# A change to a kernel

A Trainium2 kernel in raw Bass. Each change is traced through the code before it is run; then its result is given, and at the end why.

## The inputs

From the reference program:

~~~python
D_MODEL = 1024
BATCH = 1
SEQ = 256
DEPTH = 2
N_A_LAYERS = DEPTH // 2
N_B_LAYERS = DEPTH - N_A_LAYERS
GLA_HEADS = 4
GLA_KEY_DIM = D_MODEL // 2
GLA_VAL_DIM = D_MODEL
GLA_HK = GLA_KEY_DIM // GLA_HEADS
GLA_HV = GLA_VAL_DIM // GLA_HEADS
GLA_GATE_RANK = 16
GLA_GATE_NORM = 16.0
GLA_CHUNK = 64
A_PROJ = 2 * GLA_KEY_DIM + 2 * GLA_VAL_DIM + GLA_GATE_RANK
SWA_HEAD_DIM = 64
SWA_Q_HEADS = D_MODEL // SWA_HEAD_DIM
SWA_GROUP = 8
SWA_KV_HEADS = SWA_Q_HEADS // SWA_GROUP
WINDOW = 128
BLOCK = 128
KV_PROJ = 2 * SWA_KV_HEADS * SWA_HEAD_DIM
REL_BUCKETS = 32
REL_MAX_DIST = 128
D_FF = 4 * D_MODEL
EPS = 1e-6
NEG = -1e30
DEPTH_2 = 1
GRID_W = 64
HEAD_DIM_A = 128
N_Q_HEADS_A = 8
N_KV_HEADS_A = 2
ROPE_THETA = 10000.0
Q_BLOCK = 128
HEAD_DIM_B = 64
N_HEADS_PER_DIL = 4
DIL_PAIRS = ((128, 1), (512, 4), (2048, 16))
N_HEADS_B = N_HEADS_PER_DIL * len(DIL_PAIRS)
BAND_BLOCK = 64
N_REL_BUCKETS = 32
REL_MAX_DIST_2 = 1024
D_FF_2 = 4 * D_MODEL
D_PLE = 256
NORM_EPS = 1e-6
def setup_inputs(seed=0):
    out = dict(first_inputs(seed))
    for name, value in second_inputs(seed + 1).items():
        if name != "x":
            out[name + "_2"] = value
    return out
def setup_inputs(seed=0):
    import zlib
    import numpy as np
    out = dict(_drawn_inputs(seed))
    spreads = {}
    factors = {'a_onorm': 5.153,
     'kv_norm': 8.0,
     'b_sinks': 6.324,
     'ln_mlp': 3.58,
     'ln_final': 2.669,
     'norm_mix_g_2': 4.493,
     'b_gate_2': 8.0,
     'q_norm_g_2': 8.0,
     'k_norm_g_2': 8.0,
     'norm_ple_g_2': 62.84,
     'norm_mlp_g_2': 3.688}
    for name, (base, spread) in spreads.items():
        noise = np.random.default_rng([zlib.crc32(name.encode()), seed]).standard_normal(out[name].shape)
        drawn = base * np.exp(spread * noise) if base else spread * noise
        out[name] = __import__('jax').numpy.asarray(drawn.astype(out[name].dtype))
    for name, factor in factors.items():
        out[name] = (out[name] * factor).astype(out[name].dtype)
    return out
~~~

## The kernel

This version passes the check below. Parts that the changes do not touch are left out, as marked.

~~~python
from contextlib import ExitStack
import concourse.bass as bass
from concourse import mybir
import numpy as np
ALU = mybir.AluOpType
ACT = mybir.ActivationFunctionType
F32 = mybir.dt.float32
F32R = mybir.dt.float32r
I32 = mybir.dt.int32
AX = mybir.AxisListType.X
T, D, FF = 256, 1024, 4096
EPS = 1e-6
# ... lines 13 to 15 left out
    def then_inc(self, *a):
        return self
# ... lines 18 to 22 left out
class Marks:
    def __init__(self, nc, ctx, banks):
        self.nc, self.ctx, self.banks = nc, ctx, banks
        self.sems, self.value, self.tile, self.blocks = {}, {}, {}, []
# ... lines 27 to 29 left out
        self.n, self.used, self.held, self.met, self.before = {}, {}, {}, {}, {}
# ... lines 31 to 34 left out
    def up(self, name, key=0, step=1):
        self.n[name] = self.n.get(name, 0) + step
        self.value[name, key] = (name, self.n[name])
        return self.sem(name), step
    def up_dma(self, name, key=0):
        return self.up("d_" + name, key, 16)
    def at(self, name, key=0):
        if not self.counted:
            return self.value.get((name, key), (name, 0))
        return self.value[name, key]
    def dma(self, name, key=0):
        return self.at("d_" + name, key)
    def due(self, who, *events):
        for name, v in events:
            if v and self.met.get((who, name), 0) < v:
                self.met[who, name] = v
                yield self.sem(name), v
    def take(self, tile, *ns):
        if not self.counted:
            self.before[tile] = [self.held[n] for n in ns if n in self.held]
            self.used[ns[0]] = self.used.get(ns[0], 0) + 1
            self.tile[tile] = ns[0], self.used[ns[0]], self.before[tile]
            for n in ns:
                self.held[n] = tile
        return self.banks[:, ns[0], :]
    def bank(self, tile):
        return self.banks[:, self.tile[tile][0] if tile in self.tile else 0, :]
# ... lines 62 to 70 left out
    def filled(self, tile):
        return self.sem("ps%d_full" % self.tile[tile][0]), 1
    def emptied(self, tile):
        return self.sem("ps%d_read" % (self.tile[tile][0] if tile in self.tile else 0)), 1
    def full(self, tile):
        b, n, _ = self.tile.get(tile, (0, 0, 0))
        return "ps%d_full" % b, n
    def empty(self, tile):
        b, n, _ = self.tile.get(tile, (0, 0, 0))
        return "ps%d_read" % b, n
# ... lines 81 to 96 left out
        self.S, self.A = S, A
        M, RR, xs = S["M"], S["RR"], S["xs"]
        self.M, self.x, self.xs, self.G, self.RB, self.st = M, S["x"], xs, S["G"], S["RB"], S["st"]
        self.ident, self.raw, self.hi, self.lo = S["ident"], S["raw"], S["hi"], S["lo"]
# ... lines 101 to 104 left out
        self.hT, self.yT = (self.hT2[:, :, 0:T], self.hT2[:, :, T:2 * T]), parts(4096)
# ... lines 106 to 114 left out
        self.V = M[:, 8192:10240].rearrange("p (c n) -> p c n", c=2)
# ... lines 116 to 138 left out
        self.SG = M[:, 6144:8192].rearrange("p (c n) -> p c n", c=2)
# ... lines 140 to 166 left out
LAST = [(0, 0, 512), (1, 0, 512), (0, 512, 1024), (1, 512, 768), (1, 768, 1024)]
GAIN = {0: 0, 1: 16, 2: 8, 3: 24, 4: 76, 5: 48, 6: 56}
def x_ready(K, s, c, n):
    if s == 0:
        return K.dma("x%d" % n)
    if s in (1, 5):
        return K.empty(("pa" if s == 1 else "po", 512 * n, c))
    if s == 3:
        return K.empty(("pr", n, c))
    return K.empty(("dn", {2: 0, 4: 1, 6: 2}[s], n, c))
# ... lines 177 to 180 left out
def tensor_program(pe, K, V):
    A, x, ident = V.A, V.x, V.ident
    hT, yT, uT, oB = V.hT, V.yT, V.uT, V.oB
    turn = {"misc": 0, "acc": 0, "block": 0}
    count = {"qk": 0}
    def misc():
        turn["misc"] += 1
        return 4 + (turn["misc"] - 1) % 4
# ... lines 189 to 195 left out
    def due(*events):
        return K.due("pe", *events)
    def take(tile, *banks):
        b = K.take(tile, *banks)
        for w in due(*K.vacant(tile)):
            pe.wait_ge(*w)
        return b
    def mm(out, lhsT, rhs, start, stop):
        return pe.matmul(out, lhsT, rhs, start=start, stop=stop, skip_group_check=True)
    def tr(out, in_):
        n = in_.shape[0]
        return pe.transpose(out, in_, ident[0:n, 0:n])
# ... lines 208 to 214 left out
    def stand_high(out, j, hi, cols, xT, ks, ready, first):
        for k in ks:
            await_(K.at("w_hi", (0, k // 2) if j == 0 and k < 4 else j), ready(k))
# ... lines 218 to 224 left out
    def weights_stand(out, j, hi, lo, cols, xT, ks, ready, first, last):
        stand_high(out, j, hi, cols, xT, ks, ready, first)
        return stand_low(out, j, lo, cols, xT, ks, last)
    def k_tiles(part):
        return [part[:, k, :] for k in range(part.shape[1])]
    def weights_move(out, j, hi, lo, cols, xT, tok, ks, k0, ready, first, last):
        for k in ks:
            await_(K.at("w_hi", j), ready(k))
# ... lines 233 to 243 left out
        hi = V.hi[:, j % NS, 0:kt * n].rearrange("p (k n) -> p k n", k=kt)
        lo = V.lo[:, j % NS, 0:kt * n].rearrange("p (k n) -> p k n", k=kt)
        return j, hi, lo
    def gemm_a(name, w, c0, n, xT, ready, hook=None, after=None):
        kt = xT[0].shape[1]
        for f in range(0, n, 256):
# ... lines 250 to 271 left out
            t.then_inc(*K.filled(tile))
# ... lines 273 to 276 left out
    def gemm_up(name, w, c0, n, ready, hook=None):
        def part(b, i, j, hi, lo, ks):
            for k in ks:
                await_(K.at("w_hi", j), ready(k))
# ... lines 281 to 286 left out
        for f in range(0, n, 256):
# ... lines 288 to 298 left out
            if not hook:
                t.then_inc(*K.filled(tile))
                K.value["w_used", j] = K.full(tile)
                yield
        for tile, b, j, hi, lo in blocks if hook else []:
            for i in range(2):
                t = part(b, i, j, hi, lo, range(4, 8))
            t.then_inc(*K.filled(tile))
            K.value["w_used", j] = K.full(tile)
            yield
    def gemm_b(name, w, c0, n, xT, ready, pairs=None, short=()):
        xT = xT if isinstance(xT[0], list) else [k_tiles(part) for part in xT]
        kt = len(xT[0])
        for f in range(0, n, 512):
# ... lines 313 to 316 left out
            for k0 in range(0, kt, per):
                j, hi, lo = block(w[k0 * 128:(k0 + per) * 128, c0 + f:c0 + f + m], per, m)
                for c in range(2):
# ... lines 320 to 323 left out
                    t = weights_move(bank[c][:, 0:mc], j, hi, lo, slice(0, mc), xT, slice(c * 128, c * 128 + 128),
                                     range(k0, k0 + per), k0, ready, k0 == 0, k0 + per == kt)
                    if k0 + per == kt:
                        t.then_inc(*K.filled(tile))
                    if c == 0:
                        yield
                if k0 + per == kt:
                    K.value["w_used", j] = K.full(tile)
                else:
                    t.then_inc(*K.up("w_used", j))
                yield
    def last_use(name, key):
        K.value[name, key] = K.at("w_used", turn["block"] - 1)
    def norm_turn(s, k2):
        tile = ("nt", s, k2)
        b = take(tile, 2 * (k2 - 2) if s in (0, 1, 2, 3, 5) and k2 > 1 else 4 + k2 if s == 2 else misc())
        for j in range(2):
            k = 2 * k2 + j
            for c in range(2):
                for w in due(K.dma("id"), x_ready(K, s, c, k // 4)):
                    pe.wait_ge(*w)
                t = tr(b[:, j * 256 + c * 128:j * 256 + c * 128 + 128], x[:, c, k * 128:k * 128 + 128])
        t.then_inc(*K.filled(tile))
    def norm_early(s):
        norm_turn(s, 0)
        norm_turn(s, 1)
    def norm_rest(s):
# ... lines 351 to 356 stand in the diff
        b = take(tile, misc())
        for w in due(K.at("dg", s), K.at("ones")):
            pe.wait_ge(*w)
        mm(b[:, 0:256], V.S["ones"][:, :], V.S["dg"][:, :, :].rearrange("p c t -> p (c t)"), True, True).then_inc(
            *K.filled(tile))
    def turn_parts(name, src, half, ready):
        for i in range(2):
            k2 = 4 * half + 2 * i
            tile = (name, half, i)
            b = take(tile, misc())
            for w in due(ready):
                pe.wait_ge(*w)
            for j in range(2):
                for c in range(2):
                    t = tr(b[:, j * 256 + c * 128:j * 256 + c * 128 + 128],
                           src[:, c, (k2 + j) * 128:(k2 + j) * 128 + 128])
            t.then_inc(*K.filled(tile))
# ... lines 374 to 381 left out
    def mlp(l, up, down, s, after):
# ... lines 383 to 400 left out
        def last_chunk(c4):
# ... lines 402 to 405 left out
            for n, c in ((0, 0), (0, 1), (1, 0), (1, 1)):
# ... lines 407 to 414 left out
                t.then_inc(*K.filled(("dn", l, n, c)))
            K.value["w_used", blocks[1][0]] = K.full(("dn", l, 1, 1))
# ... lines 417 to 425 left out
    def spin(n):
        for w in due(K.at("ones")):
# ... lines 428 to 440 stand in the diff
    kdt, kt_, qt, VV, AT, ST = V.kdt, V.kt, V.qt, V.V, V.AT, V.ST
    def after_qk(f):
# ... lines 443 to 445 left out
    g = gemm_a(("qk",), W, 0, 1024, hT, h_ready(0), lambda: norm_rest(0), after_qk)
    for _ in range(4):
        next(g)
    run_all((gemm_a(("glr",), W, 3072, 16, hT, h_ready(0)), 1))
    tile = ("g", 1)
    b = take(tile, misc())
    for w in due(K.dma("g16", 6)):
        pe.wait_ge(*w)
    tr(b[:, 0:60], V.M[0:60, 15000:15128]).then_inc(*K.filled(tile))
    tabs, sel = V.S["tabs"], V.S["sel"]
    def line(i):
# ... lines 457 to 465 left out
        t.then_inc(*K.filled(tile))
    def gates():
        for h2 in range(2):
# ... lines 469 to 475 left out
            t.then_inc(*K.filled(tile))
# ... lines 477 to 486 left out
    def attn_gla():
        for h2 in range(2):
# ... lines 489 to 497 left out
            t.then_inc(*K.filled(tile))
            yield
            tile = ("at", h2)
# ... lines 501 to 508 left out
            t.then_inc(*K.filled(tile))
            yield
        v_ready = [K.empty(("v", f, c)) for f in (0, 512) for c in range(2)]
        def states(h2, *chunks):
# ... lines 513 to 515 left out
            for j in range(2):
                h = 2 * h2 + j
                for c, b in zip(chunks, banks_):
# ... lines 519 to 522 left out
                    if j == 1:
                        t.then_inc(*K.filled(("gs", c, h2)))
# ... lines 525 to 531 left out
        for c2 in range(2):
            for h2 in range(2):
# ... lines 534 to 546 left out
                t.then_inc(*K.filled(tile))
# ... lines 548 to 568 left out
    turn_parts("to", V.O, 0, K.at("gated", 0))
    run_all((gg, 1))
    last_use("hT_free", 1)
    project("pa", A["a_w_out"][0], 1, "to", lambda: turn_parts("to", V.O, 1, K.at("gated", 1)))
    mlp(0, A["w_up"][0], A["w_down"][0], 1, 2)
    last_use("mlp_end", 0)
    kvT, oT = yT, yT
    jq, hq, lq = block(A["b_w_q"][0][:, 0:256], 8, 256)
# ... lines 577 to 593 stand in the diff
    t.then_inc(*K.filled(("q2",)))
    K.value["w_used", jq] = K.full(("q2",))
    rows_scale(2)
    kv_part(0, range(4, 8)).then_inc(*K.filled(("kk",)))
    kv_part(1, range(4, 8)).then_inc(*K.filled(("vt",)))
    K.value["w_used", jk] = K.full(("vt",))
    def q_ready(p):
        return K.empty(("q2",) if p < 2 else ("q", p))
    def scores(p):
# ... lines 603 to 606 left out
        for w in due(q_ready(p), K.empty(("kk",))):
# ... lines 608 to 612 left out
        t.then_inc(*K.filled(tile))
    def turned(p):
# ... lines 615 to 623 left out
        t.then_inc(*K.filled(tile))
    def values(p):
# ... lines 626 to 639 left out
        t.then_inc(*K.filled(tile))
    def v_turned():
# ... lines 642 to 646 left out
        t.then_inc(*K.filled(("kv",)))
# ... lines 648 to 660 left out
    def q_products():
        for f in (256, 512, 768):
            j, hi, lo = block(A["b_w_q"][0][:, f:f + 256], 8, 256)
            for i in range(2):
# ... lines 665 to 667 left out
                t.then_inc(*K.filled(tile))
                yield
            K.value["w_used", j] = K.full(tile)
    def projection():
        w, o_parts = A["b_w_out"][0], [k_tiles(part) for part in oT]
        for k0, n in ((0, 0), (0, 1), (4, 0), (4, 1)):
            j, hi, lo = block(w[k0 * 128:k0 * 128 + 512, 512 * n:512 * n + 512], 4, 512)
            for c in range(2):
# ... lines 676 to 682 left out
                if k0:
                    t.then_inc(*K.filled(tile))
# ... lines 685 to 875 left out
    t.then_inc(*K.filled(("pT",)))
# ... lines 877 to 882 left out
    for f in (0, 512):
        bs = acc_pair()
        tiles = [(("pg", i), take(("pg", i), misc() if i == 4 else bs[LAST[i][0]])) + LAST[i]
                 for i in range(5) if LAST[i][1] // 512 * 512 == f]
        for k0 in (0, 4):
            j, hi, lo = block(A["w_ple_gate_2"][0][k0 * 128:k0 * 128 + 512, f:f + 512], 4, 512)
            for tile, b, c, n0, n1 in tiles:
                t = weights_move(b[:, 0:n1 - n0], j, hi, lo, slice(n0 - f, n1 - f), h_parts, slice(c * 128, c * 128 + 128),
                                 range(k0, k0 + 4), k0, ready, k0 == 0, k0 == 4)
                if k0:
                    t.then_inc(*K.filled(tile))
# ... lines 894 to 897 left out
    j, hi, lo = block(A["w_ple_2"][0][:, 768:1024], 2, 256)
    tile = ("pw", 768, 1)
    b = take(tile, misc())
    weights_move(b[:, 0:256], j, hi, lo, slice(0, 256), [k_tiles(part) for part in pT], slice(128, 256), range(2), 0,
                 lambda k: K.empty(("pT",)), True, True).then_inc(*K.filled(tile))
def vector_program(dve, K, V):
    A, M, x, xs, G, RB, st = V.A, V.M, V.x, V.xs, V.G, V.RB, V.st
    S, hT, yT, oB = V.S, V.hT, V.yT, V.oB
# ... lines 906 to 908 left out
    def due(*events):
        return K.due("dve", *events)
    def tt(out, a, b, op):
        return dve.tensor_tensor(out, a, b, op)
# ... lines 913 to 916 left out
    def stt(out, a, s, b, op0, op1):
        return dve.scalar_tensor_tensor(out=out, in0=a, scalar=s, in1=b, op0=op0, op1=op1)
# ... lines 919 to 922 left out
    def lows_to(n):
        while block["lo"] < min(n, len(K.blocks)):
            j = block["lo"]
            block["lo"] += 1
            _, kt, m = K.blocks[j]
            r, h, l = V.raw[:, j % 3, 0:kt * m], V.hi[:, j % NS, 0:kt * m], V.lo[:, j % NS, 0:kt * m]
            half = kt * m // 2
            for w in due(K.at("w_hi", j)):
                dve.wait_ge(*w)
            tt(l[:, 0:half], r[:, 0:half], h[:, 0:half].bitcast(F32), ALU.subtract)
            tt(l[:, half:], r[:, half:], h[:, half:].bitcast(F32), ALU.subtract).then_inc(*K.up("w_lo", j))
    def take(beside=0):
        block["i"] += 1
        lows_to(block["i"] + 1)
    def early():
        lows_to(block["i"] + 2)
# ... lines 939 to 960 left out
    def norm_lows(s, k2, col, lo, hi):
        b = K.bank(("nt", s, k2))
        for j in range(2):
            k = 2 * k2 + j
            t = stt(lo[:, k, :], b[:, j * 256:j * 256 + 256], G[:, col + k:col + k + 1], hi[:, k, :].bitcast(F32),
# ... lines 966 to 971 stand in the diff
        t.then_inc(*(K.up("hT_lo", (s, k2)) if s == 2 else K.emptied(("nt", s, k2))))
    def norm_early(s):
        norm_turn(s, 0)
        norm_turn(s, 1)
    def norm_rest(s):
        for k2 in (2, 3):
            norm_turn(s, k2)
    def kv_lows(*k2s):
        for k2 in k2s:
            for w in due(K.at("kv_hi", k2), K.at("mlp_end", 0)):
                dve.wait_ge(*w)
            norm_lows(2, k2, 32, yT[1], yT[0]).then_inc(*K.emptied(("nt", 2, k2)))
# ... lines 984 to 1004 left out
    def turn_parts(name, half, free):
        for i in range(2):
            tile = (name, half, i)
            k2 = 4 * half + 2 * i
            for w in due(K.at("tp_hi", tile)):
                dve.wait_ge(*w)
            h_, l_ = V.two(yT[0], k2), V.two(yT[1], k2)
            b = K.bank(tile)
            if name == "ty" and half == 0:
                h_, l_ = hT[0][:, k2 + 4:k2 + 6, :], hT[1][:, k2 + 4:k2 + 6, :]
                b = b.rearrange("p (k t) -> p k t", k=2)
            tt(l_, b, h_.bitcast(F32), ALU.subtract).then_inc(*K.emptied(tile))
    def add_x(tile, n, c):
# ... lines 1018 to 1020 left out
        tt(xc, xc, K.bank(tile), ALU.add).then_inc(*K.emptied(tile))
    def add_scaled(tile, n, c, s):
# ... lines 1023 to 1025 left out
        stt(xc, K.bank(tile), st[:, 6 + c:7 + c], xc, ALU.mult, ALU.add).then_inc(*K.emptied(tile))
# ... lines 1027 to 1034 left out
    def mlp(l, s, after):
        state = {"n": 0, "late": []}
        def fill(n):
            tile = ("up", l, n // 2 * 2, n % 2 * 256)
# ... lines 1039 to 1042 left out
            tt(r2, r2, K.pair(tile, T), ALU.add).then_inc(*K.emptied(tile))
            for w in due(K.empty(tile)):
                dve.wait_ge(*w)
            stt(r, r, 0.0, r, ALU.max, ALU.mult).then_inc(*K.up("up_u", (l, n)))
            state["late"].append(n)
        def u_lows():
            for n in state["late"]:
                for w in due(K.at("u_hi", (l, n))):
                    dve.wait_ge(*w)
                tt(V.u_part(n, 1), V.up_r(n), V.u_part(n, 0).bitcast(F32), ALU.subtract).then_inc(*K.up("u_lo", (l, n)))
# ... lines 1053 to 1079 left out
    dve.tensor_copy(G[:, 0:16], K.bank(("g", 0))[:, 0:16]).then_inc(*K.emptied(("g", 0)))
    for w in due(K.empty(("g", 0))):
        dve.wait_ge(*w)
    def first_low(i):
        h = (slice(0, 512), slice(512, 1024), slice(1024, 2048))[i]
        for w in due(K.at("w_hi", (0, i) if i < 2 else 0)):
            dve.wait_ge(*w)
        tt(V.lo[:, 0, h], V.raw[:, 0, h], V.hi[:, 0, h].bitcast(F32), ALU.subtract).then_inc(
            *K.up("w_lo", (0, i) if i < 2 else 0))
    norm_early(0)
    first_low(0)
    first_low(1)
# ... lines 1092 to 1097 stand in the diff
    def ev_qk(f):
        if f == 0:
            diagonals(0)
        if f == 256:
            rows_scale(0)
        for f2 in {0: [], 256: [0, 256]}.get(f, [f]):
# ... lines 1104 to 1106 left out
            stt(M[:, 2 * f2:2 * f2 + 512], K.bank(tile), 128 ** -0.5 if f2 < 512 else 1.0, RB[:, :], ALU.mult,
# ... lines 1108 to 1123 left out
    dve.tensor_copy(G[:, 16:76], K.bank(("g", 1))[:, 0:60]).then_inc(*K.emptied(("g", 1)))
    for w in due(K.empty(("g", 1))):
        dve.wait_ge(*w)
    tt(G[:, 76:84], G[:, 40:48], G[:, 68:76], ALU.mult).then_inc(*K.up("g_both"))
# ... lines 1128 to 1136 left out
    def gates():
# ... lines 1138 to 1150 left out
        stt(e1, bc, -1.0, bc, ALU.mult, ALU.max).then_inc(*K.up("g_abs"))
# ... lines 1152 to 1172 left out
        tt(kd.rearrange("p (g t) -> p g t", t=64), b3, b3[:, :, 63:64].broadcast_to([128, 16, 64]),
           ALU.subtract).then_inc(*K.up("g_rest"))
# ... lines 1175 to 1188 left out
    def ev_gate(f, m, c):
# ... lines 1190 to 1192 left out
        stt(V.GT[:, c, f:f + m], K.bank(tile), st[:, 4 + c:5 + c], xs[:, c, 0:512], ALU.mult, ALU.mult).then_inc(
            *K.emptied(tile))
    def attn_gla():
        for h2 in range(2):
            yield
            tile = ("at", h2)
# ... lines 1199 to 1239 left out
        gain = S["onorm"].rearrange("p (a n) -> p a n", a=1).broadcast_to([128, 2, 256])
# ... lines 1241 to 1273 left out
    gg = gemm_b(1024, 8, ev_gate)
    for _ in range(6):
        next(gg)
# ... lines 1277 to 1284 stand in the diff
    mlp(0, 1, 2)
    m_free = K.empty(("dn", 0, 1, 1))
    oT = yT
    kv_lows(0, 1)
    take()
    norm_rest(2)
# ... lines 1291 to 1297 stand in the diff
    for w in due(K.full(("kk",)), m_free, *rb(2)):
        dve.wait_ge(*w)
    for g in range(2):
        for half in range(2):
# ... lines 1302 to 1307 stand in the diff
        pp = K.pair(("sc", p), 384)
        s, c = V.sw_s(p), cc(p)
        for w in due(K.full(("sc", p)), K.dma("bias1", 7), *rb(2), *([K.full(("pt", p - 3))] if p >= 3 else [])):
            dve.wait_ge(*w)
        stt(s[:, :, 0:128], pp[:, :, 0:128], st[:, 6:7], V.BS[:, 2 * p:2 * p + 2, 128:256], ALU.mult, ALU.add)
        stt(s[:, :, 128:384], pp[:, :, 128:384], st[:, 7:8], V.BS[:, 2 * p:2 * p + 2, :], ALU.mult,
            ALU.add).then_inc(*K.emptied(("sc", p)))
# ... lines 1315 to 1337 left out
    def lows(p):
        for w in due(K.at("pv_hi", p)):
            dve.wait_ge(*w)
        tt(oT[1][:, p, :], K.bank(("pv", p))[:, 0:256], oT[0][:, p, :].bitcast(F32), ALU.subtract).then_inc(
# ... lines 1342 to 1359 left out
    at = 0
# ... lines 1361 to 1393 left out
    def ev_q(f):
# ... lines 1395 to 1397 left out
        stt(M[:, 2 * f:2 * f + 512], K.bank(tile), 0.125, RB[:, :], ALU.mult, ALU.mult).then_inc(*K.emptied(tile))
    def rope():
        s = st[:, 32:64]
        for c in range(2):
# ... lines 1402 to 1406 left out
            dve.tensor_reduce(s[:, 0:10], V.RT.rearrange("p (h d) -> p h d", d=128), AX, ALU.add).then_inc(
# ... lines 1408 to 1437 left out
            tt(X, X, V.RT, ALU.add).then_inc(*K.up("rope", c))
# ... lines 1439 to 1465 left out
    def di_lows(p):
        tile = ("do", p)
        for w in due(K.at("di_hi", p)):
            dve.wait_ge(*w)
        tt(oB[1][:, p, :], K.bank(tile)[:, 0:256], oB[0][:, p, :].bitcast(F32), ALU.subtract).then_inc(*K.emptied(tile))
# ... lines 1471 to 1473 left out
        for w in due(K.full(tile), K.at("rstd", 4)):
# ... lines 1475 to 1498 left out
    def fu_lows(h):
# ... lines 1500 to 1502 left out
        tt(oA[1][:, h, :], K.bank(tile)[:, 0:256], oA[0][:, h, :].bitcast(F32), ALU.subtract).then_inc(*K.emptied(tile))
    def attentions():
# ... lines 1505 to 1528 left out
        di_lows(0)
        yield
        fu_shares(0)
        fu_max(1)
        yield
# ... lines 1534 to 1544 stand in the diff
        fu_max(4)
        yield
        fu_shares(4)
# ... lines 1548 to 1561 left out
    def ev_ga(f, m, c):
# ... lines 1563 to 1565 left out
        stt(V.SA[:, c, f:f + m], K.bank(tile), st[:, 4 + c:5 + c], V.BG[:, f:f + m], ALU.mult, ALU.add).then_inc(
            *K.emptied(tile))
    def ev_gb(f, m, c):
# ... lines 1569 to 1571 left out
        stt(V.SB[:, c, f:f + m], K.bank(tile), st[:, 4 + c:5 + c], V.BG2[:, f:f + m], ALU.mult, ALU.add).then_inc(
# ... lines 1573 to 1582 left out
    def ev_ya(f, m, c):
# ... lines 1584 to 1591 left out
        tt(m_, m_, s, ALU.add).then_inc(*K.up("mix", f if c else (f, 0)))
# ... lines 1593 to 1608 left out
    tt(pT[1].rearrange("p k t -> p (k t)"), K.bank(("pT",)), pT[0].rearrange("p k t -> p (k t)").bitcast(F32),
       ALU.subtract).then_inc(*K.emptied(("pT",)))
# ... lines 1611 to 1613 left out
    early()
# ... lines 1615 to 1619 left out
    def add(i):
        c, n0, n1 = LAST[i]
        s, xc, n = V.SG[:, c, n0:n1], x[:, c, n0:n1], n0 // 512
        for w in due(K.empty(("pg", i)), K.full(("pw", 768, 1)) if i == 4 else K.empty(("pw", 512 * n, c))):
            dve.wait_ge(*w)
        d = step(tt(s, s, K.bank(("pw", 768, 1))[:, 0:256] if i == 4 else V.PW[:, c, n0:n1], ALU.mult))
        for w in due(d, K.full(("nt", 6, 3)), x_ready(K, 6, c, n)):
            dve.wait_ge(*w)
# ... lines 1628 to 1636 stand in the diff
    add(1)
    take()
# ... lines 1639 to 1646 stand in the diff
                             ALU.add, st[:, 44:45]).then_inc(*K.up("end_last"))
    gain(1, 1)
# ... lines 1649 to 1658 stand in the diff
    block = {"i": 0, "hi": 0}
    count = {"qk": 0}
    own = {"n": 0}
    def due(*events):
        return K.due("act", *events)
    def actf(out, in_, f, **k):
        return act.activation(out, in_, f, **k)
    def copy(out, in_, **k):
        return act.activation(out, in_, ACT.Copy, **k)
# ... lines 1668 to 1671 left out
    def highs_to(n):
        while block["hi"] < min(n, len(K.blocks)):
# ... lines 1674 to 1678 left out
            copy(V.hi[:, j % NS, 0:kt * m], V.raw[:, j % 3, 0:kt * m]).then_inc(*K.up("w_hi", j))
    def take(beside=0):
        i = block["i"]
        block["i"] += 1
        highs_to(i + 3 - beside)
    def early():
        highs_to(block["i"] + 3)
# ... lines 1686 to 1707 left out
    def norm_highs(s, k2, col, hi):
        b = K.bank(("nt", s, k2))
        for j in range(2):
            k = 2 * k2 + j
            t = copy(hi[:, k, :], b[:, j * 256:j * 256 + 256], scale=G[:, col + k:col + k + 1])
        return t
# ... lines 1714 to 1719 stand in the diff
        norm_turn(s, 1)
    def norm_rest(s):
        for k2 in (2, 3):
            norm_turn(s, k2)
    def kv_highs(*k2s):
        for k2 in k2s:
            for w in due(K.at("hT_lo", (2, k2)), K.at("u_free", (0, 6))):
                act.wait_ge(*w)
            norm_highs(2, k2, 32, yT[0]).then_inc(*K.up("kv_hi", k2))
# ... lines 1729 to 1734 left out
    def turn_parts(name, half, free):
        for i in range(2):
            tile = (name, half, i)
            for w in due(K.full(tile), *free):
                act.wait_ge(*w)
            k2, b = 4 * half + 2 * i, K.bank(tile)
            if name == "ty" and half == 0:
                t = copy(hT[0][:, k2 + 4:k2 + 6, :], b.rearrange("p (k t) -> p k t", k=2))
            else:
                t = copy(V.two(yT[0], k2), b)
            t.then_inc(*K.up("tp_hi", tile))
# ... lines 1746 to 1753 left out
    def mlp(l, s, after, m_free, u_free):
        state = {"n": 0}
        def fill(n):
            tile = ("up", l, n // 2 * 2, n % 2 * 256)
# ... lines 1758 to 1761 left out
            copy(r.rearrange("p (i t) -> p i t", i=2), low).then_inc(*K.up("up_low", (l, n)))
            for w in due(K.at("up_u", (l, n)), *(u_free if n < 4 else [K.at("u_free", (l, n // 2 - 2))])):
                act.wait_ge(*w)
            copy(V.u_part(n, 0), r).then_inc(*K.up("u_hi", (l, n)))
# ... lines 1766 to 1773 left out
            run_all((gemm_a(512, evac), 1))
            take()
            take()
# ... lines 1777 to 1795 stand in the diff
    squares(0, *all_x(K, 0))
    def ev_qk(f):
        count["qk"] += 1
# ... lines 1799 to 1803 left out
    def gates():
# ... lines 1805 to 1808 left out
        d = step(actf(e1, e1, ACT.Exp, scale=-1.0))
# ... lines 1810 to 1818 left out
        actf(V.kt, bc, ACT.Exp, scale=-1.0).then_inc(*K.up("g_ek"))
        for w in due(K.at("g_rest")):
            act.wait_ge(*w)
        actf(kd, kd, ACT.Exp, scale=-1.0).then_inc(*K.up("g_ekd"))
# ... lines 1823 to 1827 left out
    def ev_v(f, m, c):
        for w in due(K.full(("v", f, c)), K.at("rstd", 0)):
            act.wait_ge(*w)
        copy(V.V[:, c, f:f + m], K.bank(("v", f, c)), scale=st[:, 4 + c:5 + c]).then_inc(*K.emptied(("v", f, c)))
    last_gate = []
    def ev_gate(f, m, c):
# ... lines 1834 to 1836 left out
        actf(xs[:, c, 0:512], K.bank(tile), ACT.Sigmoid, scale=st[:, 4 + c:5 + c]).then_inc(*K.up("gt_sig", (f, c)))
        last_gate.append(K.empty(tile))
    def attn_gla():
        for h2 in range(2):
# ... lines 1841 to 1843 left out
            copy(V.kdt[:, h2 * 512:h2 * 512 + 512], K.bank(tile)).then_inc(*K.emptied(tile))
# ... lines 1845 to 1848 left out
        for c2 in range(2):
            for h2 in range(2):
# ... lines 1851 to 1853 left out
                copy(V.O[:, c2, h2 * 512:h2 * 512 + 512], K.bank(tile)).then_inc(*K.emptied(tile))
# ... lines 1855 to 1887 left out
    copy(M[:, 0:512], K.bank(("q2",))).then_inc(*K.emptied(("q2",)))
# ... lines 1889 to 1891 left out
    copy(V.VT, K.bank(("vt",))[:, 0:256]).then_inc(*K.emptied(("vt",)))
# ... lines 1893 to 1904 left out
    def turned(p):
# ... lines 1906 to 1908 left out
        copy(V.sw_v(p), K.pair(tile, 384)).then_inc(*K.emptied(tile))
    def highs(p):
        for w in due(K.full(("pv", p))):
            act.wait_ge(*w)
        copy(oT[0][:, p, :], K.bank(("pv", p))[:, 0:256]).then_inc(*K.up("pv_hi", p))
# ... lines 1914 to 1949 left out
        for w in due(K.full(tile), K.at("rstd", 4)):
# ... lines 1951 to 1989 left out
    def fu_exp(h):
# ... lines 1991 to 1994 left out
        for c in range(2):
            t = actf(s[:, c * 256:c * 256 + 256], b[:, c * 256:c * 256 + 256], ACT.Exp, bias=v[:, 2 + c:3 + c],
                     scale=V.q_scale(h, 1)[:, c:c + 1], accum_out=v[:, 4 + c:5 + c])
        t.then_inc(*K.emptied(tile))
    def fu_turned(h):
# ... lines 2000 to 2002 left out
        copy(V.fu_p(h), K.bank(tile)).then_inc(*K.emptied(tile))
    def fu_highs(h):
# ... lines 2005 to 2007 left out
        copy(oA[0][:, h, :], K.bank(tile)[:, 0:256]).then_inc(*K.up("fu_hi", h))
# ... lines 2009 to 2091 left out
    copy(oB[0].rearrange("p k t -> p (k t)"), K.bank(("pT",))).then_inc(*K.up("pT_hi"))
    mlp(2, 5, 6, K.full(("ty", 1, 1)), [K.empty(("po", 512, 1))])
    def ev_pw(f, m, c):
# ... lines 2095 to 2098 left out
        copy(V.PW[:, c, f:f + n], K.bank(tile)[:, 0:n]).then_inc(*K.emptied(tile))
# ... lines 2100 to 2106 left out
    def sig(i):
        c, n0, n1 = LAST[i]
        for w in due(K.full(("pg", i)), K.at("rstd", 6)):
            act.wait_ge(*w)
        actf(V.SG[:, c, n0:n1], K.bank(("pg", i))[:, 0:n1 - n0], ACT.Sigmoid, scale=st[:, 4 + c:5 + c]).then_inc(
            *K.emptied(("pg", i)))
    def square(i):
        c, n0, n1 = LAST[i]
        for w in due(K.at("x_end", i)):
            act.wait_ge(*w)
        actf(V.PW[:, c, n0:n1], x[:, c, n0:n1], ACT.Square, scale=1.0 / 32, accum_out=st[:, 40 + i:41 + i]).then_inc(
            *K.up("end_sq", i))
    take()
    take()
# ... lines 2121 to 2126 stand in the diff
    sig(3)
# ... lines 2128 to 2134 stand in the diff
        copy(s, s, scale=st[:, 48 + c:49 + c]).then_inc(*K.up("y_first", (c, n)))
    for w in due(K.at("y_first", (1, 1))):
        act.wait_ge(*w)
    act.dma_start(A["out"][0, 128:256, 512:1024], V.SG[:, 1, 512:1024]).then_inc(*K.up_dma("out", 3))
def pool_program(pool, K, V):
    A, M, st, S = V.A, V.M, V.st, V.S
    def due(*events):
        return K.due("pool", *events)
# ... lines 2143 to 2146 left out
    def tt(out, a, b, op):
        return pool.tensor_tensor(out, a, b, op)
    def rstd(s, at, *events):
        for w in due(K.at("ssq_a", s), K.at("ssq_d", s), *events):
            pool.wait_ge(*w)
        ts(st[:, 2:4], st[:, 0:2], 1.0 / D, EPS, ALU.mult, ALU.add).then_inc(*K.up("mean", s))
# ... lines 2153 to 2155 left out
    def eighth(s):
        for w in due(K.at("rstd", s)):
            pool.wait_ge(*w)
        ts(st[:, 6:8], st[:, 4:6], 0.125, None, ALU.mult, None).then_inc(*K.up("p8", s))
    def squared(s):
        for w in due(K.at("rstd", s)):
# ... lines 2162 to 2167 left out
    memset("ones", S["ones"][:, :], 1.0)
    memset("tab_end", S["tab"][32:33, :], -1e30)
    memset("half", S["half_"][:, :], -0.5)
# ... lines 2171 to 2180 stand in the diff
        pool.wait_ge(*w)
    for i in range(4):
        n, a, h = (8, 0, 16) if i == 0 else (16, 64 + 64 * i, 4)
# ... lines 2184 to 2192 left out
    ts(st[:, 16:24], st[:, 8:16], 1.0 / 256, EPS, ALU.mult, ALU.add).then_inc(*K.up("mean", "o"))
# ... lines 2194 to 2196 left out
    rstd(1, 4).then_inc(*K.up("rstd", 1))
    squared(1)
    rstd(2, 4).then_inc(*K.up("rstd", 2))
# ... lines 2200 to 2203 left out
    for p in range(8):
# ... lines 2205 to 2208 left out
        tt(c[:, 8:12].rearrange("p (b h) -> p b h", b=2), c[:, 4:8].rearrange("p (b h) -> p b h", b=2), skb,
           ALU.add).then_inc(*K.up("sw_sink", p))
    rstd(3, 4).then_inc(*K.up("rstd", 3))
# ... lines 2212 to 2222 left out
    rstd("4a", 32).then_inc(*K.up("rstd", "4a"))
    rstd("4b", 34).then_inc(*K.up("rstd", "4b"))
    for w in due(K.at("rstd", "4b")):
        pool.wait_ge(*w)
    tt(st[:, 4:6], st[:, 32:34], st[:, 34:36], ALU.mult).then_inc(*K.up("rstd", 4))
    eighth(4)
    for c in range(2):
# ... lines 2230 to 2232 left out
        ts(s[:, 10:20], s[:, 0:10], 1.0 / 128, EPS, ALU.mult, ALU.add).then_inc(*K.up("mean", ("ro", c)))
# ... lines 2234 to 2242 left out
    rstd(5, 4).then_inc(*K.up("rstd", 5))
    squared(5)
    rstd(6, 4).then_inc(*K.up("rstd", 6))
    for c in range(2):
        for w in due(K.at("end_sq", c)):
            pool.wait_ge(*w)
        ts(st[:, 52 + c:53 + c], st[:, 40 + c:41 + c], EPS, None, ALU.add, None).then_inc(*K.up("end_sum", c))
    for c, i in ((0, 2), (1, 3)):
        for w in due(K.at("end_sum", c), K.at("end_sq", i)):
            pool.wait_ge(*w)
        tt(st[:, 52 + i:53 + i], st[:, 52 + c:53 + c], st[:, 40 + i:41 + i], ALU.add).then_inc(*K.up("end_sum%d" % c, 0))
    for c, at in ((0, 54), (1, 44)):
        for w in due(K.at("end_sum0") if c == 0 else K.at("end_last")):
            pool.wait_ge(*w)
        tt(st[:, 48 + c:49 + c], st[:, at:at + 1], S["half_"][:, 0:1], ALU.pow).then_inc(*K.up("rstd", ("end", c)))
def sync_program(sp, K, V):
    A, S, M = V.A, V.S, V.M
    state = {"block": 0}
    def due(*events):
        return K.due("sp", *events)
    def load(name, key, out, in_, *events):
        for w in due(*events):
            sp.wait_ge(*w)
        sp.dma_start(out, in_).then_inc(*K.up_dma(name, key))
    def weights_to(n):
        while state["block"] < min(n, len(K.blocks)):
            j = state["block"]
            state["block"] += 1
            src, kt, m = K.blocks[j]
            for w in due(*([K.at("w_lo", j - 3)] if j >= 3 else [])):
                sp.wait_ge(*w)
            dst = V.raw[:, j % 3, 0:kt * m].rearrange("p (k n) -> p k n", k=kt)
            sp.dma_start(dst, src.rearrange("(k p) n -> p k n", p=128)).then_inc(*K.up_dma("w%d" % (j % 3), j))
# ... lines 2276 to 2278 left out
    for n in range(2):
        load("x%d" % n, 0, V.x[:, :, n * 512:n * 512 + 512], xd[:, :, n * 512:n * 512 + 512])
        w = K.blocks[0][0][512 * n:512 * n + 512, :] if K.blocks else A["a_w_in"][0][0:512, 0:256]
# ... lines 2282 to 2288 stand in the diff
        load("g16", i, M[n:n + k, 15000:15128], rows(A[name]))
        n += k
    load("gk2", 0, S["gk2"][:, :], A["a_w_gk2"][0])
# ... lines 2292 to 2298 stand in the diff
    weights_to(7)
    for i in range(2):
        load("scr1", i, bass.AP(tensor=A["scr1"].tensor, offset=8 * i * (16 * 400 + 1),
                                ap=[[16 * 400 + 1, 8], [400, 16], [1, 383]]), M[:, 14336:14719], K.empty(("br", 0)))
    for g in range(3):
        if g < 2:
            weights_to(8 + g)
        load("scr2", g, bass.AP(tensor=A["scr2"].tensor, offset=4 * g * 528,
                                ap=[[12 * 528 + 1, 16], [528, 4], [1, 511]]),
             M[0:64, 14848 + 512 * g:15359 + 512 * g], K.empty(("br", g + 1)))
    for n in range(2):
# ... lines 2310 to 2321 stand in the diff
    weights_to(109)
    load("bg", 0, V.BG, spread(A["b_gate_2"][:, 0:1024]), K.at("rope", 1))
    weights_to(113)
    load("bg", 1, V.BG2, spread(A["b_gate_2"][:, 1024:2048]), K.full(("dt", 3, 1)))
    weights_to(117)
    load("p", 0, V.PT, A["p_2"][0, 0].rearrange("(c p) n -> p c n", p=128), K.full(("fv", 7)))
# ... lines 2328 to 2336 stand in the diff
def build(nc, A):
    with ExitStack() as ctx:
        def sb(name, shape, dt=F32):
            return ctx.enter_context(nc.sbuf_tensor(name, shape, dt))
        A = dict(A)
        A["scr1"] = nc.dram_tensor("scr1", (16, 16, 400), F32, kind="Internal").ap()
        A["scr2"] = nc.dram_tensor("scr2", (16, 12, 528), F32, kind="Internal").ap()
        S = {
            "raw": sb("raw", [128, 3, SLOT]), "hi": sb("whi", [128, NS, SLOT], F32R),
            "lo": sb("wlo", [128, NS, SLOT], F32R),
            "M": sb("M", [128, 18432]), "RR": sb("RR", [128, 9216], F32R), "x": sb("x", [128, 2, D]),
            "xs": sb("xs", [128, 2, D]), "ident": sb("ident", [128, 128]), "rope": sb("rope", [128, 512]),
            "scan": sb("scan", [128, 256]), "mask": sb("mask", [128, 128], I32),
            "G": sb("G", [128, 84]), "ones": sb("ones", [128, 128]), "dg": sb("dg", [128, 2, 128]),
            "RB": sb("RB", [128, 512]), "tab": sb("tab", [33, 28]),
            "st": sb("st", [128, 64]), "cc": sb("cc", [128, 96]), "ebl": sb("ebl", [128, 16]),
# ... lines 2353 to 2368 left out
        banks = ctx.enter_context(nc.psum_tensor("ps", [128, 8, 512], F32))
        V = Views(S, A)
        K = Marks(nc, ctx, banks)
# ... lines 2372 to 2378 left out
        K.counted = True
# ... lines 2380 to 2427 left out
def kernel(**inputs):
# ... lines 2429 to 2431 left out
    arrays, A = {}, {}
# ... lines 2433 to 2436 left out
    for name, a in arrays.items():
        A[name[3:]] = nc.dram_tensor(name, a.shape, mybir.dt.from_np(a.dtype), kind="ExternalInput").ap()
    A["out"] = nc.dram_tensor("out_0", (1, T, D), F32, kind="ExternalOutput").ap()
# ... lines 2440 to 2442 left out
~~~

## The check

Each version is built for the chip and then run in the instruction-level simulator with its race detector on. The run must end, and the outputs must be finite and agree with the reference within bounds. A version can fail by a data race, a semaphore race, a deadlock, NaN or inf, wrong values, a read of memory that it has not written, or a refusal by the build. The simulator fills memory that was never written with NaN and refuses most reads of bytes that still belong to an earlier tile. The race detector takes semaphore waits and drains, with what follows from them, as order. Queue order serves between TensorE's matmuls and transposes, except in the row-tile case below; on another engine it does not order a compute instruction's write after an earlier compute instruction's read, whatever the distance. It also counts as data races, when nothing orders them, two engines on one PSUM bank and 32-partition quadrant, reads included; two matmuls from different row tiles of one tiling mode into one bank and quadrant; and two Pool instructions in which different Q7 cores both read or both write the same 16 partitions, the cores being counted from each operand's start partition. A wait on an engine's compute instruction covers its earlier compute instructions. Most reads of SBUF or PSUM bytes last written under another tensor's name are refused, padding included.

## Change 1, to the kernel above

~~~diff
--- before.py
+++ after.py
@@ -351,6 +351,8 @@
         for k2 in (2, 3):
             norm_turn(s, k2)
     def h_ready(s):
+        if s == 0:
+            return lambda k: K.empty(("nt", 0, k // 2)) if k % 2 else K.at("h0_lo", k)
         return lambda k: K.empty(("nt", s, k // 2)) if s != 2 else K.at("hT_lo", (2, k // 2))
     def rows_scale(s):
         tile = ("rbt", s)
@@ -428,13 +430,12 @@
             pe.wait_ge(*w)
         for _ in range(n):
             mm(K.banks[:, 3, 0:128], V.S["ones"][:, :], V.S["ones"][:, :], True, True)
-    spin(6)
+    spin(7)
     tile = ("g", 0)
     b = take(tile, 0)
     for w in due(K.dma("id"), K.dma("g0")):
         pe.wait_ge(*w)
     tr(b[:, 0:16], V.M[0:16, 0:128]).then_inc(*K.filled(tile))
-    spin(2)
     norm_early(0)
     spin(4)
     W = A["a_w_in"][0]
@@ -577,17 +578,18 @@
     jk, hk, lk = block(A["w_kv"], 8, 256)
     cols = [slice(0, 128), slice(128, 256)]
     q_bank = take(("q2",), 6)
-    k_bank, v_bank = take(("kk",), 7), take(("vt",), 3)
+    k_bank = take(("kk",), 7)
     def q_part(i, ks):
         return weights_stand(q_bank[:, 256 * i:256 * i + 256], jq, hq, lq, cols[i], hT, ks, h_ready(2),
                              i == 0 and ks[0] == 0, ks[-1] == 7)
     def kv_part(i, ks):
-        return weights_stand((k_bank, v_bank)[i][:, 0:256], jk, hk, lk, cols[i], kvT, ks,
+        return weights_stand((v_bank if i else k_bank)[:, 0:256], jk, hk, lk, cols[i], kvT, ks,
                              lambda k: K.empty(("nt", 2, k // 2)), ks[0] == 0, ks[-1] == 7)
     q_part(0, range(4))
     norm_rest(2)
     q_part(1, range(4))
     kv_part(0, range(4))
+    v_bank = take(("vt",), 3)
     kv_part(1, range(4))
     q_part(0, range(4, 8))
     t = q_part(1, range(4, 8))
@@ -966,6 +968,15 @@
                     ALU.mult, ALU.subtract)
         return t
     def norm_turn(s, k2):
+        if s == 0:
+            b = K.bank(("nt", 0, k2))
+            for j in range(2):
+                k = 2 * k2 + j
+                for w in due(K.at("h0_hi", k)):
+                    dve.wait_ge(*w)
+                stt(hT[1][:, k, :], b[:, j * 256:j * 256 + 256], G[:, k:k + 1], hT[0][:, k, :].bitcast(F32), ALU.mult,
+                    ALU.subtract).then_inc(*(K.emptied(("nt", 0, k2)) if j else K.up("h0_lo", k)))
+            return
         for w in due(K.at("hT_hi", (s, k2))):
             dve.wait_ge(*w)
         t = norm_lows(s, k2, GAIN[s], hT[1], hT[0])
@@ -1092,6 +1103,7 @@
     norm_rest(0)
     first_low(2)
     block["lo"] = 1
+    lows_to(2)
     squares(0, *all_x(K, 0))
     bc, e1, qt, kt_, kd, O, ST, AT = V.bc, V.e1, V.qt, V.kt, V.kd, V.O, V.ST, V.AT
     ev = {}
@@ -1277,8 +1289,9 @@
         next(attn, None)
         next(attn, None)
     run_all((attn, 1))
+    early()
+    turn_parts("to", 0, None)
     next(gg)
-    turn_parts("to", 0, None)
     run_all((gg, 1))
     gated()
     project("pa", 1, lambda: turn_parts("to", 1, None))
@@ -1291,7 +1304,6 @@
     squares(2, *xs_free(2), *all_x(K, 2))
     kv_lows(2, 3)
     diagonals(2)
-    take()
     for w in due(K.full(("rbt", 2))):
         dve.wait_ge(*w)
     dve.tensor_copy(RB[:, 0:256], K.bank(("rbt", 2))[:, 0:256]).then_inc(*K.emptied(("rbt", 2)))
@@ -1302,6 +1314,7 @@
             t = tt(V.KT[64 * half:64 * half + 64, g, :], K.bank(("kk",))[64 * g:64 * g + 64, 0:256],
                    RB[64 * g:64 * g + 64, 0:256], ALU.mult)
     t.then_inc(*K.emptied(("kk",)))
+    take()
     def cc(p):
         return S["cc"][:, 32 * (p % 3):32 * (p % 3) + 32]
     def soft(p):
@@ -1534,11 +1547,11 @@
         fu_shares(1)
         yield
         fu_max(2)
-        yield
         fu_lows(0)
+        di_lows(1)
+        yield
         fu_shares(2)
         fu_max(3)
-        di_lows(1)
         yield
         fu_lows(1)
         fu_shares(3)
@@ -1628,9 +1641,9 @@
         tt(xc, xc, s, ALU.add).then_inc(*K.up("x_end", i))
     def gain(c, n):
         h = slice(512 * n, 512 * n + 512)
-        for w in due(K.at("x_end", 4 if n else c), K.dma("fin")):
-            dve.wait_ge(*w)
-        tt(V.SG[:, c, h], x[:, c, h], M[:, h], ALU.mult).then_inc(*K.up("x_gain", (c, n)))
+        for w in due(K.at("x_end", (4 if c else 2) if n else c), K.at("fin_ps") if n else K.dma("fin")):
+            dve.wait_ge(*w)
+        tt(V.SG[:, c, h], x[:, c, h], K.bank(("pg", 0)) if n else M[:, h], ALU.mult).then_inc(*K.up("x_gain", (c, n)))
     take()
     take()
     add(0)
@@ -1639,8 +1652,10 @@
     gain(0, 0)
     gain(1, 0)
     take()
-    for i in (2, 3, 4):
-        add(i)
+    add(2)
+    add(3)
+    gain(0, 1)
+    add(4)
     for w in due(K.at("x_end", 4), K.at("end_sum1")):
         dve.wait_ge(*w)
     dve.tensor_tensor_reduce(V.PW[:, 1, 768:1024], x[:, 1, 768:1024], x[:, 1, 768:1024], 1.0 / D, st[:, 55:56], ALU.mult,
@@ -1649,10 +1664,6 @@
     for w in due(K.at("rstd", ("end", 1)), K.at("x_gain", (1, 0))):
         dve.wait_ge(*w)
     ts(V.SG[:, 1, 0:512], V.SG[:, 1, 0:512], st[:, 49:50], None, ALU.mult, None).then_inc(*K.up("y_end", (1, 0)))
-    for w in due(K.at("rstd", ("end", 0)), K.at("x_end", 2)):
-        dve.wait_ge(*w)
-    stt(V.SG[:, 0, 512:1024], x[:, 0, 512:1024], st[:, 48:49], M[:, 512:1024], ALU.mult, ALU.mult).then_inc(
-        *K.up("y_end", (0, 1)))
 def scalar_program(act, K, V):
     A, M, x, xs, G, st, S = V.A, V.M, V.x, V.xs, V.G, V.st, V.S
     hT, yT, oB = V.hT, V.yT, V.oB
@@ -1714,6 +1725,12 @@
     def norm_turn(s, k2):
         for w in due(K.full(("nt", s, k2)), gains_ready(K, s), *([K.at("hT_free", s)] if s else [])):
             act.wait_ge(*w)
+        if s == 0:
+            for j in range(2):
+                k = 2 * k2 + j
+                copy(hT[0][:, k, :], K.bank(("nt", 0, k2))[:, j * 256:j * 256 + 256], scale=G[:, k:k + 1]).then_inc(
+                    *K.up("h0_hi", k))
+            return
         norm_highs(s, k2, GAIN[s], hT[0]).then_inc(*K.up("hT_hi", (s, k2)))
     def norm_early(s):
         norm_turn(s, 0)
@@ -1777,19 +1794,12 @@
         take()
         take(1)
         norm_early(after)
-    def first_high(i):
-        h = slice(512 * i, 512 * i + 512)
-        for w in due(K.dma("w_first")):
-            act.wait_ge(*w)
-        copy(V.hi[:, 0, h], V.raw[:, 0, h]).then_inc(*K.up("w_hi", (0, i)))
+    act.dma_start(M[0:16, 0:128], A["ln_mix"].rearrange("a (k p) -> (a k) p", p=128)).then_inc(*K.up_dma("g0"))
     act.dma_start(S["ident"][:, :], A["c_ident"]).then_inc(*K.up_dma("id"))
-    act.dma_start(M[0:16, 0:128], A["ln_mix"].rearrange("a (k p) -> (a k) p", p=128)).then_inc(*K.up_dma("g0"))
     for w in due(K.at("ones")):
         act.wait_ge(*w)
     copy(st[:, 63:64], S["ones"][:, 0:1])
     norm_early(0)
-    first_high(0)
-    first_high(1)
     norm_rest(0)
     block["hi"] = 1
     highs_to(2)
@@ -2121,6 +2131,9 @@
     for i in range(2):
         sig(i)
         square(i)
+    for w in due(K.empty(("pg", 0)), K.dma("fin")):
+        act.wait_ge(*w)
+    copy(K.bank(("pg", 0)), M[:, 512:1024]).then_inc(*K.up("fin_ps"))
     take()
     take()
     sig(2)
@@ -2128,7 +2141,7 @@
     square(2)
     sig(4)
     square(3)
-    for c, n in ((0, 0), (1, 1)):
+    for c, n in ((0, 0), (0, 1), (1, 1)):
         s = V.SG[:, c, 512 * n:512 * n + 512]
         for w in due(K.at("rstd", ("end", c)), K.at("x_gain", (c, n))):
             act.wait_ge(*w)
@@ -2171,10 +2184,11 @@
     memset("scan_all", S["scan"][:, :], 1.0)
     memset("scan_one", S["scan"][:, :].rearrange("p (c t) -> p c t", t=64)[:, :, 0:1], 0.0)
     pool.memset(V.AT, 0.0).then_inc(*K.up("at_zero"))
-    for w in due(K.dma("w0", 0)):
-        pool.wait_ge(*w)
-    pool.tensor_copy(V.hi[:, 0, 1024:2048], V.raw[:, 0, 1024:2048]).then_inc(*K.up("w_hi_p"))
-    K.value["w_hi", 0] = K.at("w_hi_p")
+    for i, h in enumerate((slice(0, 512), slice(512, 1024), slice(1024, 2048))):
+        for w in due(K.dma("w0", 0) if i == 2 else K.dma("w_first")):
+            pool.wait_ge(*w)
+        pool.tensor_copy(V.hi[:, 0, h], V.raw[:, 0, h]).then_inc(*K.up("w_hi_p", i))
+        K.value["w_hi", (0, i) if i < 2 else 0] = K.at("w_hi_p", i)
     rstd(0, 4).then_inc(*K.up("rstd", 0))
     eighth(0)
     for w in due(K.dma("tab", 1)):
@@ -2282,7 +2296,7 @@
         load("w0" if n else "w_first", 0, V.raw[:, 0, 1024 * n:1024 * n + 1024].rearrange("p (k n) -> p k n", k=4),
              w.rearrange("(k p) n -> p k n", p=128))
     state["block"] = 1
-    weights_to(4)
+    weights_to(3)
     n = 0
     for i, (name, k) in enumerate((("ln_mlp", 16), ("kv_norm", 8), ("norm_mix_g_2", 8), ("norm_mlp_g_2", 8),
                                    ("norm_ple_g_2", 8), ("a_b_gk", 4), ("ln_final", 8))):
@@ -2292,7 +2306,9 @@
     load("tab", 0, S["tab"][0:32, 0:16], A["rel_table"])
     load("tab", 1, S["tab"][0:32, 16:28], A["rel_bias_2"])
     load("sel", 0, S["sel"], A["c_sel"])
+    weights_to(4)
     load("msk", 0, S["mask"][:, :], A["c_mask"])
+    weights_to(6)
     for i, (dst, name) in enumerate((("onorm", "a_onorm"), ("qg", "q_norm_g_2"), ("kg", "k_norm_g_2"),
                                      ("sink", "b_sinks"))):
         load("bc", i, S[dst], spread(A[name]))
@@ -2310,12 +2326,12 @@
         load("rope", 2 * n, S["cos"][:, n, :], A["c_cos"][n * 128:n * 128 + 128, :], K.full(("gate", 1)))
         load("rope", 2 * n + 1, S["sin"][:, n, :], A["c_sin"][n * 128:n * 128 + 128, :])
     for a in range(8):
-        weights_to(20 + a)
+        weights_to(20 + 3 * a)
         load("bias1", a, V.BS[16 * a:16 * a + 16], bass.AP(tensor=A["scr1"].tensor, offset=127 - 16 * a, ap=[
             [16 * 400, 16], [400, 16], [1, 256]]), K.dma("scr1", 1), K.full(("to", 1, 1)))
     weights_to(60)
     for a in range(8):
-        weights_to(61 + a)
+        weights_to(61 + 3 * a)
         load("bias2", a, V.BB[16 * a:16 * a + 16], bass.AP(tensor=A["scr2"].tensor, offset=127 - 16 * a, ap=[
             [12 * 528, 16], [528, 12], [1, 384]]), K.dma("scr2", 2), K.empty(("pr", 1, 1)))
     load("lnf", 0, M[:, 0:1024], spread(A["ln_final"]))
@@ -2328,9 +2344,9 @@
     weights_to(127)
     load("fin", 0, M[:, 0:1024], spread(A["final_norm_g_2"]), K.full(("pT",)))
     weights_to(len(K.blocks))
-    for c, n in ((0, 0), (1, 0), (0, 1)):
+    for c, n in ((0, 0), (0, 1), (1, 0)):
         load("out", 2 * c + n, A["out"][0, c * 128:c * 128 + 128, n * 512:n * 512 + 512],
-             V.SG[:, c, n * 512:n * 512 + 512], K.at("y_end" if c or n else "y_first", (c, n)))
+             V.SG[:, c, n * 512:n * 512 + 512], K.at("y_end" if c else "y_first", (c, n)))
     for name, n in K.n.items():
         if name.startswith("d_"):
             sp.wait_ge(K.sem(name), n)
~~~

### Trace

1. The hunks, in order.
- 351: `h_ready(0)` waits on `h0_lo` for even k and on `K.empty(("nt",0,k//2))` for odd k.
- 428: `spin(6)` becomes `spin(7)` and `spin(2)` goes; bank 3.
- 577: the `take(("vt",), 3)` moves after `kv_part(0, range(4))`.
- 966: DVE `norm_turn` for s=0 works per k; reads the `nt` bank, writes `hT[1]`, waits `h0_hi`, raises `h0_lo` or emptied.
- 1092: `lows_to(2)` is added; `raw`, `hi`, `lo` slot 1.
- 1277: `early()` is added; `turn_parts("to",0)` comes before `next(gg)`.
- 1291, 1302: DVE `take()` moves after the `kk` evacuation.
- 1534: `fu_lows(0)` and `di_lows(1)` move one yield earlier.
- 1628, 1639, 1649: `gain` for n=1 reads bank `("pg",0)`; `gain(0,1)` is added; `y_end (0,1)` goes.
- 1714: ACT `norm_turn` for s=0 raises `h0_hi` after each copy.
- 1777: `first_high` goes; the `g0` and `id` loads swap.
- 2121: ACT copies `M[:,512:1024]` into bank `("pg",0)`, raising `fin_ps`.
- 2128: ACT scales (0,1) as well; `y_first`.
- 2171: Pool makes all three copies into `hi[:,0]`; `w_hi_p`.
- 2282, 2292, 2310: the `weights_to` points shift.
- 2328: store order and waits of `out`.

2. Hunks 966 and 1714, the s=0 norm tiles. PE's `norm_turn` takes one bank per tile. For s=0, k2=0 and 1 go to `misc()`. `turn["misc"]` starts at 0 and `("g",0)` takes bank 0 directly, so these are banks 4 and 5. k2=2 and 3 go to `2*(k2-2)`, banks 0 and 2. Four transposes fill columns 0:512 of that bank on all 128 partitions.

ACT, k2=0: it waits on `K.full(("nt",0,0))` and the gains once, before the loop. Then:
- j=0: `copy(hT[0][:,0,:], bank4[:,0:256])`, `h0_hi` becomes 1.
- j=1: `copy(hT[0][:,1,:], bank4[:,256:512])`, `h0_hi` becomes 2. No wait stands between the two copies.

DVE, k2=0:
- j=0: waits `K.at("h0_hi",0)`, value 1, then `stt(hT[1][:,0,:], bank4[:,0:256], ...)`, `h0_lo` becomes 1.
- j=1: waits `h0_hi` ≥ 2, reads `bank4[:,256:512]`, raises emptied.

Is DVE's j=0 read of bank 4 ordered against ACT's j=1 read of bank 4? DVE's wait covers only ACT's first copy. DVE's preceding printed waits are on its own `K.empty(("g",0))`, which involves no ACT instruction of this tile. ACT's second copy waits on nothing from DVE; `h0_lo` is awaited only by PE in `h_ready`. Both become ready at the same event, `h0_hi` = 1. In the passing version `hT_hi` rose only on the last copy returned by `norm_highs`, so DVE began after ACT had left the bank; that closing wait is gone for s=0.

The columns are disjoint, but the Trainium skill, page "PSUM — Partial Sum Buffer", states that a ScalarE read and a VectorE read of one bank and quadrant collide even at disjoint columns. The check counts that pair, reads included. All four quadrants are shared. This is an unordered pair on bank 4.

Middle trip, k2=1: ACT raises 3 and 4; DVE k=2 waits for 3 and reads bank 5 beside ACT's k=3 copy. Last trip, k2=3: DVE k=6 waits for 7 and reads bank 2 beside ACT's k=7 copy. The conflict recurs on every tile.

3. Hunk 351. For even k, PE waits `h0_lo`, raised by the `stt` that wrote `hT[1][:,k]`, itself behind `h0_hi` for `hT[0][:,k]`. For odd k the emptied increment sits on the `stt` that writes `hT[1][:,k]`. Each tile still gets exactly one emptied increment, at j=1, so bank counts keep their values. Both halves of `hT` are written before PE reads them.

4. Hunks 2171 and 1777, legality and waits. Pool copies SBUF to SBUF, no PSUM operand. The slices 0:512, 512:1024 and 1024:2048 all start at partition 0, so each Q7 core stays on its own 16 partitions. `w_first` loads `raw[:,0,0:1024]`, covering i=0 and 1; `w0` key 0 covers i=2. `w_hi (0,0)`, `(0,1)` and `0` map to `w_hi_p` values 1, 2, 3, which `stand_high` and `first_low` await. The removed `first_high` carried only the `w_first` wait, and ACT no longer reads that slot. `g0` and `id` have separate semaphores, so the swap changes no count.

5. Hunks 428 and 577. `spin` writes only bank 3; the removed call's wait on `ones` is also made by `spin(7)`. The `vt` take still precedes `kv_part(1, range(4))`, its first use. Between old and new place `norm_rest(2)` takes banks 0 and 2, so the previous holder of bank 3 is the same tile.

6. Hunks 1092, 1277, 1291. `lows_to(2)` waits `w_hi` 1, which ACT raises in `highs_to(2)` straight after `norm_rest(0)`; no cycle appears. `early()` runs `lows_to` one block ahead, and ACT's `take` stays up to three ahead. The later `take()` delays the low part of the block after `jk`, used by `q_products`, after `kk`. The low part of `jk` comes from the first `take()`, `lows_to(i+1)`. The exact block indices depend on lines left out.

7. SP hunks. `weights_to(6)` before the `bc` loads needs `w_lo` 2, the `glr` block. A block holds at most 2048 values per partition. The input projection and `pa` take about 17 blocks and the first MLP 32, ending near 49. `weights_to(41)` at a=7 needs `w_lo` 37, inside that MLP, before `soft` waits on `bias1` 7. `weights_to(82)` needs `w_lo` 78, inside the second MLP, roughly blocks 58 to 89. Neither load is held behind its own consumer.

8. Hunks 2121 and 1628. ACT's fp32 write to PSUM is a legal width. It waits `K.empty(("pg",0))`, from its own `sig(0)`, and `fin`. DVE's `gain` waits `fin_ps` and has one PSUM input. Whether the second `acc_pair()` returns the bank of `("pg",0)` again is decided in lines left out. `gain(0,1)` overwrites `SG[:,0,512:1024]` after `x_end` 2, raised by the add that last read it.

9. Hunks 2128, 2328, 1534. `y_first` takes 1, 2, 3 for (0,0), (0,1), (1,1). The stores wait `y_first` for c=0 and `y_end (1,0)` for c=1, all still raised. ACT's (0,1) scale waits `rstd ("end",0)` and `x_gain (0,1)`, and `gain(0,1)` depends on nothing later in ACT's queue. `di_lows(1)` keeps its `di_hi` wait; the interleaving around it is left out.

10. Weighing. Step 2 gives a fault that follows from printed lines alone, holds on every schedule, and falls on the first norm tile near the start of the run. The open points of steps 6, 8 and 9 are only possible and come later. No new operand appears illegal for the build. The forecast is a PSUM bank conflict between ACT's k=1 copy and DVE's k=0 `stt` on the bank of `("nt",0,0)`.

Verdict before the run: it fails with a data race (chance of passing: 5 in 100).

### Result

The version failed with a data race.

~~~text
PsumBankConflict: PSUM bank conflict (core 0): DVE READ(ps) and the earlier Activation READ(ps) both use PSUM bank 4, partitions 0-31, and nothing orders them: the earlier instruction is Activation instruction #5 and engine DVE is only synchronized with Activation instructions through #4.
Prior Instruction I-7515 : ACT Activation out=[dt.float32r@RR_set+512:[[9216, 128], [1, 256]]] in=[dt.float32@ps_set+2304:[[4096, 128], [1, 256]], 0, dt.float32@G_set+1:[[84, 128], [1, 1]], 0] func=ActivationFunctionType.Copy  update:S[h0_hi]++1
Current Instruction I-5904 : DVE TensorScalarPtr wait:S[h0_hi]>=1 out=[dt.float32r@RR_set+256:[[9216, 128], [1, 256]]] in=[dt.float32@ps_set+2048:[[4096, 128], [1, 256]], dt.float32@G_set:[[84, 128], [1, 1]], dt.float32@RR_set:[[9216, 128], [1, 256]]] op0=AluOpType.mult reverse0=False op1=AluOpType.subtract reverse1=False apply_transpose=False is_tensor_scalar_addr=False is_scalar_tensor_tensor=True is_tensor_tensor_scan=False negate_second_output=False  update:S[h0_lo]++1
~~~

## Trying a fix

Step 2 found it: Activation #5 is the k=1 copy at `ps_set+2304`, DVE's `h0_hi`>=1 covers only #4, and both read bank 4. DVE must wait for the tile's last copy, key `2 * k2 + 1`; that mends all four s=0 tiles and keeps the per-k `h0_lo` handoff.

~~~diff
--- before.py
+++ after.py
@@ -973,5 +973,5 @@
             for j in range(2):
                 k = 2 * k2 + j
-                for w in due(K.at("h0_hi", k)):
+                for w in due(K.at("h0_hi", 2 * k2 + 1)):
                     dve.wait_ge(*w)
                 stt(hT[1][:, k, :], b[:, j * 256:j * 256 + 256], G[:, k:k + 1], hT[0][:, k, :].bitcast(F32), ALU.mult,
~~~

DVE now waits for `h0_hi` 2, 4, 6 and 8 before its first read of the four tiles, so both Activation reads precede both DVE reads. No count changes, and in each tile Activation's copies wait on nothing from that tile's DVE instructions, so no cycle arises. What remains is a second fault hidden by this early one: the reuse of the `("pg", 0)` bank, or the moved `turn_parts` and `early()`, which rest partly on left-out lines. A pass is likely. Chance of passing: 82 in 100.

The patched version passed the check.

The pass bears out the missing order as the fault. The patch cures it: in each s=0 tile Activation leaves the bank before DVE enters. It gives up the overlap of Activation's odd-k copy with DVE's even-k `stt`, while `h0_lo` still frees even k early for PE. One bank per k, taken in PE's `norm_turn`, could be another place to mend. No run tested the remaining hunks alone, and the patched version was not run on a chip.

## Why change 1 failed

The rule that decides the case is in the Trainium skill, page "PSUM — Partial Sum Buffer": two engines on one bank and quadrant collide, read against read included, and disjoint columns do not help. Before the change, `norm_highs(...).then_inc(*K.up("hT_hi", (s, k2)))` sat on the tile's last copy, which kept DVE out of the bank.

A chip would be harmed where the reads overlap: that page reports status 1004 and wrong read data. This kernel on a chip: not run.

The trace in hindsight. Step 2 decided it, with the real cause. Its repeats on the later tiles were not shown by a run of their own. Its clause "Both become ready at the same event" is inexact: Activation's second copy carries no wait on `h0_hi`, so only DVE's read is tied to `h0_hi` = 1; the missing order is the same.

Step 4 is false in "ACT no longer reads that slot": `highs_to` still reads `V.raw[:, j % 3, ...]`, slot 0 at j=3; only block 0 moved to Pool.

Step 6 rested on left-out block indices, step 7 on estimated block counts, step 8 on `acc_pair()`, step 9 on unseen interleaving. The patched version keeps those lines and the same banks and passes, which closes these doubts in the simulator only. The second faults that the forecast of the try kept open did not show.

To carry over. When a change splits the hand-over of a PSUM tile between two engines into finer semaphore steps, check that the producer's next piece lies in another bank or quadrant than the piece the consumer is released to access, or that a wait orders the two accesses. Disjoint columns of one bank and quadrant do not separate two engines, even when both only read.
